# Two-layer encoder with recurrent-attention mixer and routed experts

A Trainium2 kernel in Tile, and a series of changes to it. Each change is traced through the code, then its result is given.

The kernel runs `DEPTH` = 2 layers, each a `mixer` followed by `experts`, and each of these gets its own SBUF and PSUM pools. Weights arrive on `nc.sync` through the 4 slots of tag `w` and, in the experts, 3 more of tag `w2`; the matmuls run on `PE` into PSUM, while `V`, `A` and `G` do the elementwise work. The expert loop takes 16 pairs: `gather` collects tokens with a one-hot matmul, `gate_up` and `down` apply the weights, and `combine` adds a pair's result to `xr` one iteration later, except that pair 2 is added in its own iteration. After pair 2 a conditional block, `overflow()`, treats experts with more than `CH` tokens. Order comes from the recorded accesses of each tile, and a tile holds a slot of its tag from its first write until its last access.

## The inputs

The reference program's inputs, by name, type and shape:

~~~text
x: float32 [1, 256, 1024]
w_in: float32 [2, 1024, 1984]
mu_prev: float32 [2, 960]
mu_next: float32 [2, 960]
pool_w: float32 [2, 4, 64, 64]
pool_scale: float32 [2, 256]
rw_w0: float32 [2, 2, 256]
rw_w_up: float32 [2, 2, 32, 256]
rw_a0: float32 [2, 2, 256]
rw_a_up: float32 [2, 2, 32, 256]
rw_g_up: float32 [2, 64, 256]
rw_k_k: float32 [2, 256]
rw_k_a: float32 [2, 256]
rw_r_k: float32 [2, 4, 64]
rw_gn_g: float32 [2, 256]
rw_gn_b: float32 [2, 256]
q_norm: float32 [2, 64]
k_norm: float32 [2, 64]
w_o: float32 [2, 1024, 1024]
ln1_g: float32 [2, 1024]
ln1_b: float32 [2, 1024]
router_group: float32 [2, 1024, 4]
router_group_b: float32 [2, 4]
router_expert: float32 [2, 1024, 32]
router_expert_b: float32 [2, 32]
exp_gate: float32 [2, 32, 1024, 512]
exp_up: float32 [2, 32, 1024, 512]
exp_down: float32 [2, 32, 512, 1024]
ln2_g: float32 [2, 1024]
ln2_b: float32 [2, 1024]
~~~

## The kernel

This version passes the check below. Parts that the changes do not touch are left out, as marked.

~~~python
import math
from contextlib import ExitStack
import concourse.bass as bass
import concourse.tile as tile
from concourse import mybir
from concourse._compat import with_exitstack
F32 = mybir.dt.float32
I32 = mybir.dt.int32
U32 = mybir.dt.uint32
AF = mybir.ActivationFunctionType
OP = mybir.AluOpType
AX = mybir.AxisListType
DEPTH = 2
T = 256
D = 1024
HD = 64
NE = 32
CH = 64
ALPHA = float((2 * DEPTH) ** 0.25)
KAPPA = math.exp(-0.5)
LN_EPS = 1e-5
GN_EPS = 64e-5
QK_EPS = 1e-6
NCP = 36
C_UP = NCP
C_GUP = C_UP + 512
C_PW = C_GUP + 256
C_RT = C_PW + 128
C_BR = C_RT + 288
C_TOT = C_BR + 36 + 256
K_ID, K_BLK, K_TRI, K_AM = 0, 128, 256, 384
K_LN = K_AM + 256
K_L16 = K_LN + 32
K_I32 = K_L16 + 128
K_BM = K_I32 + 32
K_IOTA = K_BM + 2
K_COS = K_IOTA + 64
K_SIN = K_COS + 128
K_RC = K_SIN + 128
K_TOT = K_RC + 512
RING = 4
RING2 = 3
SETS_SIG = "sigmoid_and_others"
SETS_EXP = "natural_log_exp_and_others"
SETS_SILU = "silu_and_others"
@with_exitstack
def tile_encoder(ctx: ExitStack, tc: tile.TileContext, x_tok, x_t, w_a0, w_a1, w_b0, w_b1, w_o,
                 cols, ln_rows, consts, e_gate, e_up, e_down, out):
    nc = tc.nc
    V, A, G, PE = nc.vector, nc.scalar, nc.gpsimd, nc.tensor
    PSUM = bass.MemoryType.PSUM
    cp = ctx.enter_context(tc.tile_pool(name="const", bufs=1))
    wp = ctx.enter_context(tc.tile_pool(name="ring", bufs=RING))
    xp = ctx.enter_context(tc.tile_pool(name="x", bufs=2))
    ctx.enter_context(tc.manual_schedule())
    def x8(name):
        return xp.tile([128, 2, D], F32, name=name, tag="x8", bufs=2)
    def x8t(name):
        return xp.tile([128, 8, T], F32, name=name, tag="x8", bufs=2)
    def ring(src, n=4096):
        w = wp.tile([128, 4096], F32, name="w", tag="w", bufs=RING)
        nc.sync.dma_start(out=w[:, :n], in_=src)
        return w[:, :n]
    def load_cols(l, eng):
        t_ = cp.tile([128, C_TOT], F32, name="ly", tag="ly", bufs=1)
        eng.dma_start(out=t_, in_=cols[l])
        return t_
    def load_ln(pool, l, n):
        gb = []
        for m in range(2):
            b = pool.tile([128, D], F32, name="lnb", tag="xg", bufs=2)
            nc.sync.dma_start(out=b[0:1], in_=ln_rows[l, n + m:n + m + 1, :])
            gb.append(b)
        return gb
    def spread_ln(gb):
        for b in gb:
            G.partition_broadcast(b, b[0:1])
    xT = x8t("xT")
    nc.scalar.dma_start(out=xT, in_=x_t)
    wa0 = ring(w_a0[0], 8 * 448)
    P = load_cols(0, nc.scalar)
    kc = cp.tile([128, K_TOT], F32, name="kc")
    wa1 = ring(w_a1[0])
    nc.scalar.dma_start(out=kc, in_=consts)
    x = x8("x")
# ... lines 86 to 98 left out
    zero = cp.tile([128, 512], mybir.dt.bfloat16, name="zero")
    G.memset(zero, 0.0)
    eps = cp.tile([128, 6], F32, name="eps")
    for n, v in enumerate((LN_EPS, GN_EPS, QK_EPS, 16.0 * math.log(2.0), -0.5, 1.0)):
        G.memset(eps[:, n:n + 1], v)
    smask = cp.tile([128, 512], F32, name="smask")
    G.memset(smask, 1.0)
    G.memset(smask.rearrange("p (c t) -> p c t", t=64)[:, :, 0:1], 0.0)
    ones = cp.tile([128, 128], F32, name="ones")
    G.memset(ones, 1.0)
    TTf = []
    for d in range(2):
        t_ = cp.tile([128, 8, 64], F32, name=f"TTf{d}")
        G.memset(t_, 0.0)
        TTf.append(t_)
    eye64 = cp.tile([128, 64], F32, name="eye64")
    def clear(ps):
        PE.matmul(ps, lhsT=zero[:, 0:128], rhs=zero, start=True, stop=False, skip_group_check=True)
    def acc(ps, lhsT, rhs):
        PE.matmul(ps, lhsT=lhsT, rhs=rhs, start=False, stop=True, skip_group_check=True)
    def mm(ps, lhsT, rhs, start=True, stop=True, pos=None):
        if pos is None:
            PE.matmul(ps, lhsT=lhsT, rhs=rhs, start=start, stop=stop)
        else:
            PE.matmul(ps, lhsT=lhsT, rhs=rhs, start=start, stop=stop, tile_position=pos)
    def rsqrt_act(dst, src, bias, scale=1.0):
        A.activation(dst, src, AF.Ln, bias=bias, scale=scale)
        A.activation(dst, dst, AF.Exp, scale=-0.5)
    def half(h2):
        return slice(64 * h2, 64 * h2 + 64)
    def quad(q4):
        return slice(32 * q4, 32 * q4 + 32)
    def layer_norm(pool, v, y, gb):
        for i in range(2):
            st = pool.tile([128, 2, 6], F32, name="lnst", tag="lnst", bufs=2)
            for h in range(2):
                V.bn_stats(st[:, h], v[:, i, 512 * h:512 * h + 512])
            mv = pool.tile([128, 4], F32, name="lnmv", tag="lnmv", bufs=2)
            V.bn_aggr(mv[:, 0:2], st)
            V.tensor_scalar(mv[:, 2:3], mv[:, 1:2], LN_EPS, None, op0=OP.add)
            G.tensor_tensor(mv[:, 3:4], mv[:, 2:3], eps[:, 4:5], op=OP.pow)
            V.tensor_scalar(y[:, i], v[:, i], mv[:, 0:1], mv[:, 3:4], op0=OP.subtract, op1=OP.mult)
            V.tensor_mul(y[:, i], y[:, i], gb[0])
            V.tensor_add(y[:, i], y[:, i], gb[1])
    def transpose_x(bank, v, name):
        vt = x8t(name)
        v3 = v.rearrange("p i (c k) -> p i k c", k=8)
        for i in range(2):
            for kp in range(2):
                ps = bank("xtp").rearrange("p (k t) -> p k t", k=4)
                for k in range(4):
                    PE.transpose(ps[:, k], v3[:, i, 4 * kp + k], ident)
                A.copy(vt[:, 4 * kp:4 * kp + 4, 128 * i:128 * i + 128], ps)
        return vt
    def mixer(mix, pr, P, x, xT, wA0, wA1, wB0, wB1, wo):
        def s2(shape, name):
            return mix.tile(shape, F32, name=name, tag="r", bufs=16)
        def s4(shape, name):
            return mix.tile(shape, F32, name=name, tag="s4", bufs=6)
        def s1(shape, name):
            return mix.tile(shape, F32, name=name, tag="s1", bufs=6)
        def c2(shape, name):
            return mix.tile(shape, F32, name=name, tag="c2", bufs=6)
        def tiny(shape, name, bufs=1):
            return mix.tile(shape, F32, name=name, tag=name, bufs=bufs)
        def bank(name):
            return pr.tile([128, 512], F32, name=name, tag="r", bufs=5)
        def bankc(name):
            return pr.tile([128, 512], F32, name=name, tag="c", bufs=3)
        def col(n, rows=128):
            return P[0:rows, n:n + 1]
        def proj(bk, w, off, rows=128):
            ps = bk("pj")[0:rows, 0:256]
            for k in range(8):
                mm(ps, w[:, k, off:off + rows], xT[:, k], start=(k == 0), stop=(k == 7))
            return ps
        c0 = tiny([128, 8], "c0")
        kac = tiny([128, 2], "kac")
        def shift(ps, dst, m, rows=128):
            A.activation(dst, ps, AF.Copy, scale=c0[0:rows, m:m + 1])
            V.scalar_tensor_tensor(dst[:, 1:], ps[:, :T - 1], col(m, rows), dst[:, 1:], op0=OP.mult, op1=OP.add)
            V.scalar_tensor_tensor(dst[:, :T - 1], ps[:, 1:], col(8 + m, rows), dst[:, :T - 1],
                                   op0=OP.mult, op1=OP.add)
        ypl = tiny([128, 2, T], "ypl")
        oT = tiny([128, 4, T], "oT")
        def side():
            PW = T + 16
            dts = []
            for j in range(2):
# ... lines 188 to 195 left out
                if j == 0:
                    G.tensor_tensor(sbb[64:128, 8:8 + T], sa[64:128, 7:7 + T], sa[64:128, 9:9 + T], op=OP.add)
                    G.tensor_copy(sbb[0:64, 8:8 + T], sa[0:64, 8:8 + T])
                else:
                    G.tensor_tensor(sbb[:, 2:PW - 1], sa[:, 1:PW - 2], sa[:, 3:PW], op=OP.add)
                    G.tensor_tensor(sa[:, 4:PW - 3], sbb[:, 2:PW - 5], sbb[:, 6:PW - 1], op=OP.add)
# ... lines 202 to 209 left out
            def trig(tab, n, name):
                t_ = tiny([128, 2, 64], name)
                G.tensor_tensor(t_, tab, qn_b[:, n:n + 1].to_broadcast([128, 2, 64]), op=OP.mult)
                return t_
            gck, gsk, gcq, gsq = trig(cosc, 2, "gck"), trig(sinc, 3, "gsk"), trig(cosc, 0, "gcq"), trig(sinc, 1, "gsq")
            def rope(ps, nh, gc, gs, i, name):
                p4 = ps.rearrange("p (h d) -> p h d", h=nh)
                o = c2([128, nh, 64], name)
                t2 = c2([128, nh, 64], name + "t")
                V.tensor_tensor(o, p4, gc[:, i:i + 1].to_broadcast([128, nh, 64]), op=OP.mult)
                for hf in range(2):
                    V.tensor_tensor(t2[:, :, 32 * hf:32 * hf + 32], p4[:, :, 32 - 32 * hf:64 - 32 * hf],
                                    gs[:, i:i + 1, 32 * hf:32 * hf + 32].to_broadcast([128, nh, 32]), op=OP.mult)
                G.tensor_tensor(o, o, t2, op=OP.add)
                return o
            def rms(ps, nh, name):
                sq_ = c2([128, nh, 64], name + "q")
                A.activation(sq_.rearrange("p h d -> p (h d)"), ps, AF.Square)
                ss = tiny([128, nh], name + "s", 2)
                V.tensor_reduce(ss, sq_, axis=AX.X, op=OP.add)
                rsqrt_act(ss, ss, eps[:, 2:3], scale=1.0 / HD)
                return ss
            kT = tiny([128, T], "kT")
            qT = tiny([128, 4, T], "qT")
# ... lines 234 to 246 left out
            def q_tr(i):
                pt = bankc("pqt")
                for a in range(4):
                    PE.transpose(pt[:, 128 * a:128 * a + 128], qrs[i][:, 128 * a:128 * a + 128], ident)
                A.copy(qT[:, :, 128 * i:128 * i + 128], pt.rearrange("p (a t) -> p a t", a=4))
            for i in range(2):
# ... lines 253 to 261 left out
                if i == 0:
# ... lines 263 to 265 left out
                    A.copy(kT, pkt[:, 0:256])
                else:
                    q_tr(0)
                yield
            for j in range(2):
                ps = bankc("pl")
                for g in range(2):
                    mm(ps[half(g), 0:T], P[half(g), C_PW + 64 * j:C_PW + 64 * j + 64], dts[j][half(g)])
                A.activation(ypl[:, j], ps[:, 0:T], AF.Copy, scale=col(34 + j))
            q_tr(1)
            yield
            def scores(a, u):
# ... lines 278 to 280 left out
                mx = tiny([128, 4], "mx", 2)
                V.tensor_reduce(mx[:, 0:2], ps, axis=AX.X, op=OP.max)
                sm = tiny([128, 2], "sm", 2)
                pr_ = c2([128, 2, T], "pr")
                for i in range(2):
                    r_ = rq[i][:, 2 * a + u:2 * a + u + 1]
                    V.scalar_tensor_tensor(mx[:, 2 + i:3 + i], mx[:, i:i + 1], -1.0, r_, op0=OP.mult, op1=OP.mult)
                    A.activation(pr_[:, i], ps[:, i], AF.Exp, scale=r_, bias=mx[:, 2 + i:3 + i],
                                 accum_out=sm[:, i:i + 1])
                return pr_, sm
            def norm_t(pr_, sm):
                V.reciprocal(sm, sm)
                for i in range(2):
                    V.tensor_scalar(pr_[:, i], pr_[:, i], sm[:, i:i + 1], None, op0=OP.mult)
                pt = bankc("ptp").rearrange("p (s t) -> p s t", s=2)
                for s in range(2):
                    for i in range(2):
                        PE.transpose(pt[:, s, 128 * i:128 * i + 128], pr_[:, i, 128 * s:128 * s + 128], ident)
                pT = c2([128, 2, T], "pT")
                A.copy(pT, pt)
                return pT
            def pv(a, pts):
                po = bankc("po")
                for s in range(2):
                    for u in range(2):
                        mm(po[half(u), 0:T], Va[:, s, 64 * u:64 * u + 64], pts[u][:, s], start=(s == 0), stop=(s == 1))
                A.copy(oT[:, a], po[:, 0:T])
            yT = [ypl[:, 0], ypl[:, 1]] + [oT[:, a] for a in range(4)]
            prev, pts = None, []
            for a in range(4):
                for u in range(2):
                    cur = scores(a, u)
                    if prev is not None:
                        pts.append(norm_t(*prev))
                    if len(pts) == 2:
                        pv(a - 1, pts)
                        pts = []
                    prev = cur
                    yield
            pts.append(norm_t(*prev))
            yield
            pv(3, pts)
            for i in range(2):
                for h in range(2):
                    ps = bankc("wo")
                    for k in range(6):
                        mm(ps, yT[k][:, 128 * i:128 * i + 128], wo[h][:, k], start=(k == 0), stop=(k == 5))
                        if k == 2:
                            yield
                    o_ = x[:, i, 512 * h:512 * h + 512]
                    V.scalar_tensor_tensor(o_, o_, ALPHA, ps, op0=OP.mult, op1=OP.add)
                    yield
        gen = side()
        state = [0]
        def fill(n=1):
            for _ in range(n):
                if next(gen, gen) is gen:
                    return
                state[0] += 1
        V.tensor_scalar(c0, P[:, 0:8], -1.0, 1.0, op0=OP.mult, op1=OP.add)
        V.tensor_sub(c0, c0, P[:, 8:16])
        V.tensor_scalar(kac, P[:, 26:28], -1.0, 1.0, op0=OP.mult, op1=OP.add)
        wdad = s1([128, T], "wdad")
        shift(proj(bank, wA0, 0), wdad, 0)
        gd = s1([64, T], "gd")
        shift(proj(bank, wA0, 128, 64), gd, 1, 64)
        tw = s1([128, T], "tw")
        A.activation(tw[0:64], wdad[0:64], AF.Tanh)
        A.copy(tw[64:128], wdad[64:128])
        sgd = s1([64, T], "sgd")
        A.activation(sgd, gd, AF.Sigmoid)
        kf = s2([128, 2, T], "kf")
        pk = [proj(bank, wA0, 192 + 128 * j) for j in range(2)]
        sga = []
        for q in range(4):
            ps = bank("up").rearrange("p (j t) -> p j t", j=2)
            kd, d = q // 2, q % 2
            for j in range(2):
                o = C_UP + 256 * d + 128 * j
                mm(ps[:, j], P[half(kd), o:o + 128], tw[half(kd)])
            s = s2([128, 2, T], f"sga{q}")
            for j in range(2):
                A.activation(s[:, j], ps[:, j], AF.Sigmoid, bias=col(16 + 2 * q + j))
            sga.append(s)
            if q == 0:
                kk = s2([128, 2, T], "kk")
                for j in range(2):
                    shift(pk[j], kf[:, j], 2 + j)
                    V.tensor_scalar(kk[:, j], kf[:, j], col(24 + j), None, op0=OP.mult)
        psg = bank("gg").rearrange("p (j t) -> p j t", j=2)
        for j in range(2):
            mm(psg[:, j], P[0:64, C_GUP + 128 * j:C_GUP + 128 * j + 128], sgd)
        sq = s2([128, 512], "sq")
        kkf = kk.rearrange("p j t -> p (j t)")
        A.activation(sq, kkf, AF.Square)
        pss = bank("pss")
        mm(pss, blk, sq)
        A.preload_act_table_set(SETS_EXP)
        rn = s2([128, 512], "rn")
        ss_ = s2([128, 512], "ss")
        V.tensor_scalar(ss_, pss, 1e-24, None, op0=OP.max)
        pin, pex, pinv, pall = [], [], [], []
        for d in range(2):
            L = sga[d].rearrange("p j t -> p (j t)")
            if d == 0:
                V.tensor_tensor_scan(L, smask, L, 0.0, op0=OP.mult, op1=OP.add)
            else:
                V.tensor_tensor_scan(L[:, ::-1], smask, L[:, ::-1], 0.0, op0=OP.mult, op1=OP.add)
            L3 = L.rearrange("p (c t) -> p c t", t=64)
            Pp = mix.tile([128, 8, 65], F32, name="Pp", tag="Pp", bufs=2)
            o = 1 - d
            G.memset(Pp[:, :, 64 * d:64 * d + 1], 1.0)
            A.activation(Pp[:, :, o:o + 64], L3, AF.Exp, scale=-KAPPA)
            Pi = s2([128, 2, T], "Pi")
            A.activation(Pi.rearrange("p j t -> p (j t)"), L, AF.Exp, scale=KAPPA)
            if d == 0:
                A.activation(rn, ss_, AF.Ln, scale=float(2.0 ** 32))
                A.activation(rn, rn, AF.Exp, scale=-0.5, bias=eps[:, 3:4])
                A.activation(sq, rn, AF.Square)
            pa = tiny([128, 8], f"pall{d}")
            G.tensor_copy(pa, Pp[:, :, 64 * (1 - d)])
            pall.append(pa.rearrange("p (j c) -> p j c", j=2))
            pin.append(Pp[:, :, o:o + 64])
            pex.append(Pp[:, :, d:d + 64])
            pinv.append(Pi)
        gg = s2([128, 2, T], "gg_s")
        A.copy(gg, psg)
        rf = s2([128, 2, T], "rf")
        vf = s2([128, 2, T], "vf")
        for j in range(2):
            shift(proj(bank, wA1, 128 * j), rf[:, j], 4 + j)
        V.scalar_tensor_tensor(sq, sq, -0.5, ss_, op0=OP.mult, op1=OP.mult)
        V.scalar_tensor_tensor(rn, sq, 1.5, rn, op0=OP.add, op1=OP.mult)
        V.tensor_mul(kkf, kkf, rn)
        ch4 = "p j (c t) -> p (j c) t"
        ZR = [s4([128, 2, 2, T], "zr") for d in range(2)]
        Bt, Kt, khl = [], [], []
        for d in range(2):
            a = sga[2 + d]
            kh = s2([128, 2, T], "kh")
            for j in range(2):
                V.tensor_scalar(kh[:, j], a[:, j], col(26 + j), kac[:, j:j + 1], op0=OP.mult, op1=OP.add)
            V.tensor_tensor(ZR[d][:, 0].rearrange(ch4, t=64), kk.rearrange(ch4, t=64), pex[d], op=OP.mult)
            V.tensor_mul(a, kk, a)
            V.tensor_mul(a, a, pinv[d])
            Bt.append(a)
            G.tensor_tensor(ZR[d][:, 1].rearrange(ch4, t=64), rf.rearrange(ch4, t=64), pin[d], op=OP.mult)
            khl.append(kh)
        for d in range(2):
            G.tensor_tensor(khl[d], khl[d], kf, op=OP.mult)
            kt = s2([128, 2, T], "kt")
            G.tensor_tensor(kt, khl[d], pinv[d], op=OP.mult)
            Kt.append(kt)
        pv_ = [proj(bank, wA1, 256 + 128 * j) for j in range(2)]
        for j in range(2):
            shift(pv_[j], vf[:, j], 6 + j)
        khs = khl[0]
        G.tensor_tensor(khs, khs, khl[1], op=OP.add)
        G.tensor_tensor(khs, khs, rf, op=OP.mult)
        for j in range(2):
            G.tensor_scalar(khs[:, j], khs[:, j], col(28 + j), None, op0=OP.mult)
        psb = bank("psb")
        mm(psb, blk, khs.rearrange("p j t -> p (j t)"))
        bon = s2([128, 512], "bon")
        V.tensor_mul(bon, psb, vf.rearrange("p j t -> p (j t)"))
        def q_of(q):
            return q // 4, (q // 2) % 2, q % 2
        lp = []
        for hh in range(2):
            ps = bank("lp")[:, 0:256].rearrange("p (d q t) -> p d q t", d=2, q=4)
            for d in range(2):
                for q in range(4):
                    jh, i = q // 2, q % 2
                    for qd in range(4):
                        t0 = 128 * i + 32 * qd
                        z = ZR[d][half(hh), 0, jh, t0:t0 + 32]
                        b = Bt[d][half(hh), jh, t0:t0 + 32]
                        mm(ps[quad(qd), d, q], z if d == 0 else b, b if d == 0 else z, pos=(64 * hh, 32 * qd))
            lp.append(ps)
        xc = s2([128, 2, 2, 4, 32], "xc")
        for hh in range(2):
            V.tensor_tensor(xc[:, :, hh], lp[hh],
                            lmask.rearrange("p (d q t) -> p d q t", d=1, q=1).to_broadcast([128, 2, 4, 32]), op=OP.mult)
        lo = s2([128, 16, 2, 16], "lo")
        V.transpose(lo.rearrange("p s b r -> p s (b r)"),
                    xc.rearrange("p d h q (b s) -> p s b (d h q)", b=2))
        Tl, nMp = tiny([128, 272], "Tl"), tiny([128, 272], "nMp")
        def rc(t_):
            return t_[:, 0:256].rearrange("p (r c) -> p c r", c=16)
        V.tensor_tensor(rc(nMp), lo[:, :, 0], lo[:, :, 1], op=OP.add)
        V.tensor_tensor(rc(Tl), lo[:, :, 0], lo[:, :, 1], op=OP.add)
        V.memset(Tl.rearrange("p (a b) -> p a b", b=17)[:, :, 0:1], 1.0)
        def blkv(t_, m, lo_r, lo_c):
            n = 8 // m
            v_ = t_.rearrange("p (n e) -> p n e", n=n)[:, :, 16 * lo_r:16 * (lo_r + m)]
            return v_.rearrange("p n (r c) -> p n r c", c=16)[:, :, :, lo_c:lo_c + m]
        def lane_steps():
            for m in (2, 4, 8):
                n = 8 // m
                X = tiny([128, 64], "lx")[:, 0:n * m * m].rearrange("p (n i j) -> p n i j", n=n, i=m)
                for step in range(2):
                    pd = tiny([128, 512], "lprod")[:, 0:n * m * m * m]
                    pd = pd.rearrange("p (n i j k) -> p n i j k", n=n, i=m, j=m)
                    if step == 0:
                        a_, b_, o_ = blkv(nMp, m, m, 0), blkv(Tl, m, 0, 0), X
                    else:
                        a_, b_, o_ = blkv(Tl, m, m, m), X, blkv(Tl, m, m, 0)
                    b_ = b_.rearrange("p n k j -> p n j k")
# ... lines 489 to 498 left out
        def chunk_prod(src, d, hh, at):
            ps = bank("ap").rearrange("p (q t) -> p q t", q=4)
            for q in range(4):
                jh, i = q // 2, q % 2
                for par in range(2):
                    t0 = 128 * i + 64 * par
                    mm(ps[half(par), q].rearrange("p (a t) -> p a t", a=2), src[half(hh), jh, t0:t0 + 64],
                       ZR[d][half(hh), :, jh, t0:t0 + 64])
            V.tensor_tensor(at[:, hh].rearrange("p q a t -> p q (a t)"), ps, mb[d], op=OP.mult)
        def to_tok(view, name):
            ps = bank("tk").rearrange("p (i n) -> p i n", i=2)
            for j in range(2):
                for i in range(2):
                    PE.transpose(ps[:, i, 128 * j:128 * j + 128], view(j, i), ident)
            o = s2([128, 2, 256], name)
            A.copy(o, ps)
            return o
        fill(1)
        for d in range(2):
            at = s4([128, 2, 4, 2, 64], "ATb")
            for hh in range(2):
                chunk_prod(Bt[d], d, hh, at)
                next(lanes, None)
                fill(1 if d else 0)
            ATb[d] = at.rearrange("p h q a t -> p (h q) a t")
        Vn = to_tok(lambda j, i: vf[:, j, 128 * i:128 * i + 128], "Vn")
# ... lines 525 to 535 left out
        TA = s2([128, 16, 2, 16], "TA")
        TB = s2([128, 16, 2, 16], "TB")
        V.transpose(TA.rearrange("p q b c -> p c b q"), Tp.rearrange("p c b r -> p c (b r)"))
        V.transpose(TB.rearrange("p q b c -> p c b q"), Tp.rearrange("p c b r -> p r b c"))
        TA = TA.rearrange("p q b c -> p q (b c)")
        TB = TB.rearrange("p q b c -> p q (b c)")
        TNc = [TA[:, 0:8], TB[:, 8:16]]
        TTc = [TB[:, 0:8], TA[:, 8:16]]
        def nat(tile_, q, par):
            hh, jh, i = q_of(q)
            return tile_[half(par), i, 128 * jh + 64 * hh:128 * jh + 64 * hh + 64]
        def bank8(name):
            return bank(name).rearrange("p (q t) -> p q t", q=8)
        def b8(ap, n=64):
            return ap.rearrange("p (q t) -> p q t", q=1).to_broadcast([128, 8, n])
# ... lines 551 to 562 left out
        def bank32(name):
            return bank(name)[:, 0:256].rearrange("p (q t) -> p q t", q=8)
        def each32(ps, lhs, rhs):
            for q in range(8):
                for qd in range(4):
                    mm(ps[quad(qd), q], lhs(q, qd), rhs(q, qd), pos=(32 * qd, 32 * qd))
# ... lines 569 to 610 left out
        for d in range(2):
# ... lines 612 to 617 left out
            for par in range(2):
                sq_ = 2 * par + d
                A.activation(TTf[d][quad(sq_), :, 32 * (1 - d):32 * (1 - d) + 32], ps[quad(sq_)], AF.Copy, scale=-1.0)
        fill(1)
        Gn, W2, HT, St = [], [], [], []
# ... lines 623 to 631 left out
        for d in range(2):
# ... lines 633 to 636 left out
            w2 = s2([128, 8, 64], "W2")
            A.activation(w2, ps, AF.Copy, scale=-1.0)
            W2.append(w2)
        order = [[0, 1, 2, 3], [3, 2, 1, 0]]
        IN, PJ = [], []
# ... lines 642 to 645 left out
        for d in range(2):
            for par in range(2):
                nn = 1 if par else 2
                cs = [2 * i + par for i in range(2) if 2 * i + par != order[d][0]]
                p1 = bank("nh").rearrange("p (j c t) -> p j c t", j=2, t=64)
# ... lines 651 to 680 left out
        def chain(s):
            for d in range(2):
                c = order[d][s]
                ps = bank("st").rearrange("p (j t) -> p j t", t=64)
                for jh in range(2):
                    for hh in range(2):
                        mm(ps[half(hh), jh], IN[d][half(hh), jh, c % 2], St[d][c][half(hh), jh])
                sn = tiny([128, 2, 64], "Sn", 4)
                for jh in range(2):
                    V.scalar_tensor_tensor(sn[:, jh], ps[:, jh], pall[d][:, jh, c:c + 1], PJ[d][:, jh, c],
                                           op0=OP.mult, op1=OP.add)
                St[d][order[d][s + 1]] = sn
        wkv = s2([128, 2, 4, 64], "wkv")
        def local_out(par):
            p1 = bank("ya").rearrange("p (j i t) -> p j i t", j=2, t=64)
            clear(p1.rearrange("p j c t -> p (j c t)"))
            for d in range(2):
                for jh in range(2):
                    for i in range(2):
                        for hh in range(2):
                            q = 4 * hh + 2 * jh + i
                            acc(p1[half(hh), jh, i], nat(Vn, q, par), ATk[d][half(par), q, 1])
                            acc(p1[half(hh), jh, i], W2[d][half(par), q], ATb[d][half(par), q, 1])
            A.copy(wkv.rearrange("p j (i r) t -> p j i r t", r=2)[:, :, :, par], p1[:, :, 0:2])
# ... lines 705 to 722 left out
        sq2 = s2([128, 512], "sq2")
        A.activation(sq2, cen, AF.Square)
        fill(2)
        psv = bank("gv")
        mm(psv, blk, sq2)
        rs = s2([128, 512], "grs")
        rsqrt_act(rs, psv, eps[:, 1:2], scale=1.0 / HD)
        V.tensor_mul(cen, cen, rs)
        yrw = s2([128, 2, T], "yrw")
# ... lines 732 to 746 left out
    def experts(mo, pm, l, P, xa):
        def s2(shape, name, bufs):
            return mo.tile(shape, F32, name=name, tag=name, bufs=bufs)
        def tiny(shape, name, dt=F32, bufs=2):
            return mo.tile(shape, dt, name=name, tag=name, bufs=bufs)
        def bank(name, tag="a"):
            return pm.tile([128, 512], F32, name=name, tag=tag, bufs=2)
        nload = [0]
        def load(src):
            n = nload[0] % (RING + RING2)
            nload[0] += 1
            if RING - 1 <= n < RING - 1 + RING2:
                w = mo.tile([128, 4096], F32, name="w2", tag="w2", bufs=RING2)
                nc.sync.dma_start(out=w, in_=src)
                return w
            return ring(src)
        NPAIR = NE // 2
        def load_pair(p):
            g = [load(e_gate[l, 2 * p + a]).rearrange("p (k n) -> p k n", k=8) for a in range(2)]
            u = [load(e_up[l, 2 * p + a]).rearrange("p (k n) -> p k n", k=8) for a in range(2)]
            dn = [load(e_down[l, 2 * p + a]).rearrange("p (k n) -> p k n", k=4) for a in range(2)]
            return g, u, dn
# ... lines 769 to 771 left out
        x1 = mo.tile([128, 2, D], F32, name="x1", tag="x1", bufs=1)
# ... lines 773 to 780 left out
        for i in range(2):
# ... lines 782 to 789 left out
            g8 = tiny([128, 8], "g8", bufs=2)
            V.max(g8, gl)
            gi = tiny([128, 8], "gi", U32, bufs=2)
            V.max_index(gi, g8, gl)
# ... lines 794 to 807 left out
            for n in range(2):
                e8 = tiny([128, 8], f"e8{n}", bufs=2)
                V.max(e8, el)
                ei = tiny([128, 8], f"ei{n}", U32, bufs=2)
                V.max_index(ei, e8, el)
# ... lines 813 to 835 left out
        cm = tiny([128, 1], "cm", bufs=1)
        V.tensor_reduce(cm, slot.rearrange("p i e -> p (i e)"), axis=AX.X, op=OP.max)
        pcm = bank("pcm")
        PE.transpose(pcm[0:1, 0:128], cm, ident)
        cnt = tiny([1, 1], "cnt", I32, bufs=1)
        cnf = tiny([1, 1], "cnf", bufs=1)
        V.tensor_reduce(cnf, pcm[0:1, 0:128], axis=AX.X, op=OP.max)
        V.tensor_copy(cnt, cnf)
        A.preload_act_table_set(SETS_SILU)
# ... lines 845 to 848 left out
        def gather(slots, gates):
            oh = s2([128, 2, 2, 64], "OH", 2)
            io = iota.rearrange("p (a b s) -> p a b s", a=1, b=1).to_broadcast([128, 2, 2, 64])
            def bc(ap):
                return ap.rearrange("p i (a s) -> p i a s", s=1).to_broadcast([128, 2, 2, 64])
            V.tensor_tensor(oh, io, bc(slots), op=OP.is_equal)
            ohg = s2([128, 2, 128], "OHg", 2)
            V.tensor_tensor(ohg.rearrange("p i (a s) -> p i a s", a=2), oh, bc(gates), op=OP.mult)
            xg = s2([128, 8, 128], "xg", 2)
            for h in range(2):
                ps = bank("xg").rearrange("p (k s) -> p k s", k=4)
                for k in range(4):
                    for i in range(2):
                        mm(ps[:, k], x1k[:, i, 4 * h + k], oh[:, i].rearrange("p a s -> p (a s)"),
                           start=(i == 0), stop=(i == 1))
                A.copy(xg[:, 4 * h:4 * h + 4], ps)
            pt = bank("oht")
            for i in range(2):
                PE.transpose(pt[:, 128 * i:128 * i + 128], ohg[:, i], ident)
            oht = s2([128, T], "OHT", 2)
            A.copy(oht, pt[:, 0:T])
            return xg, oht
        def gate_up(xg, wg, wu):
            ps_g, ps_u = bank("pg", "gu"), bank("pu", "gu")
            for ps, w in ((ps_g, wg), (ps_u, wu)):
                for k in range(8):
                    wk_ = [w(a, k) for a in range(2)]
                    for a in range(2):
                        mm(ps[half(a)], xg[:, k, 64 * a:64 * a + 64], wk_[a], start=(k == 0), stop=(k == 7))
            h_ = s2([128, 512], "h", 2)
            A.activation(h_, ps_g, AF.Silu)
            V.tensor_mul(h_, h_, ps_u)
            return h_
        def down(h_, wd):
            h3 = h_.rearrange("p (c k) -> p k c", k=4)
            pt = bank("pht")
            for k in range(4):
                PE.transpose(pt[:, 128 * k:128 * k + 128], h3[:, k], ident)
            hT = s2([128, 4, 128], "hT", 2)
            V.tensor_copy(hT, pt.rearrange("p (k s) -> p k s", k=4))
            y = s2([128, D], "y", 2)
            for hf in range(2):
                ps = bank("py", "y")
                for k in range(4):
                    wk_ = [wd(a, k, hf) for a in range(2)]
                    for a in range(2):
                        mm(ps[half(a)], hT[:, k, 64 * a:64 * a + 64], wk_[a], start=(k == 0), stop=(k == 3))
                A.copy(y[:, 512 * hf:512 * hf + 512], ps)
            return y
        def combine(oht, y):
            for hf in range(2):
                for i in range(2):
                    ps = bank("pc", "c")
                    mm(ps, oht[:, 128 * i:128 * i + 128], y[:, 512 * hf:512 * hf + 512])
                    o_ = xr[:, i, 512 * hf:512 * hf + 512]
                    V.tensor_add(o_, o_, ps)
        def pair_sl(p):
            return slot[:, :, 2 * p:2 * p + 2], gate[:, :, 2 * p:2 * p + 2]
        def overflow():
            cv = nc.values_load(cnt[0:1, 0:1], min_val=0, max_val=T)
            with tc.If(cv > CH):
                sl = tiny([128, 2, NE], "osl", bufs=1)
                gt = tiny([128, 2, NE], "ogt", bufs=1)
                tmp = tiny([128, 2, NE], "otm", bufs=1)
                V.tensor_copy(sl, slot)
                V.tensor_copy(gt, gate)
                with tc.For_i(0, T // CH - 1, 1):
                    V.tensor_scalar(sl, sl, float(CH), None, op0=OP.subtract)
                    with tc.For_i(0, NPAIR, 1) as pi:
                        def wt(src, a, lo, ncol=512):
                            t_ = s2([128, 512], "ow", 2)
                            v_ = src[l].rearrange("(q a) p n -> a q p n", a=2)[a]
                            v_ = v_[bass.ds(pi, 1)].rearrange("o p n -> (o p) n")
                            nc.sync.dma_start(out=t_, in_=v_[:, lo:lo + ncol])
                            return t_
                        xg, oht = gather(sl[:, :, 0:2], gt[:, :, 0:2])
                        h_ = gate_up(xg, lambda a, k: wt(e_gate, a, 512 * k), lambda a, k: wt(e_up, a, 512 * k))
                        combine(oht, down(h_, lambda a, k, hf: wt(e_down, a, 1024 * k + 512 * hf)))
                        for z in (sl, gt):
                            V.tensor_copy(tmp[:, :, 0:NE - 2], z[:, :, 2:NE])
                            V.tensor_copy(tmp[:, :, NE - 2:NE], z[:, :, 0:2])
                            V.tensor_copy(z, tmp)
        xgs = {0: gather(*pair_sl(0))}
        done = None
        for p in range(NPAIR):
            if p + 1 < NPAIR:
                wts[p + 1] = load_pair(p + 1)
            g, u, dn = wts.pop(p)
            xg, oht = xgs.pop(p)
            h_ = gate_up(xg, lambda a, k: g[a][:, k], lambda a, k: u[a][:, k])
            if done is not None:
                combine(*done)
            if p + 1 < NPAIR:
                xgs[p + 1] = gather(*pair_sl(p + 1))
            done = oht, down(h_, lambda a, k, hf: dn[a][:, k, 512 * hf:512 * hf + 512])
            if p == 2:
                combine(*done)
                done = None
                overflow()
        nxt = None
        if l + 1 < DEPTH:
            nxt = [load_cols(l + 1, nc.sync), ring(w_a0[l + 1], 8 * 448), ring(w_a1[l + 1])]
            A.preload_act_table_set(SETS_SIG)
        gb = load_ln(mo, l, 2)
        spread_ln(gb)
        combine(*done)
        xn = x8("xn")
        layer_norm(mo, xr, xn, gb)
        xTn = transpose_x(bank, xn, "xTn") if l + 1 < DEPTH else None
        return xn, xTn, nxt
    def mixer_weights(l, a0, a1):
        w = [a0, a1, ring(w_b0[l]), ring(w_b1[l])]
        w = [t_.rearrange("p (k n) -> p k n", k=8) for t_ in w]
        return w + [[ring(w_o[l, h]).rearrange("p (k n) -> p k n", k=8) for h in range(2)]]
    nc.scalar.dma_start(out=x, in_=x_tok)
    V.tensor_copy(eye64[0:64, :], ident[0:64, 0:64])
    V.tensor_copy(eye64[64:128, :], ident[64:128, 64:128])
    w = mixer_weights(0, wa0, wa1)
    for l in range(DEPTH):
        with tc.tile_pool(name=f"mix{l}", bufs=1) as mix, tc.tile_pool(name=f"pr{l}", bufs=1, space=PSUM) as pr:
            mixer(mix, pr, P, x, xT, *w)
        with tc.tile_pool(name=f"moe{l}", bufs=1) as mo, tc.tile_pool(name=f"pm{l}", bufs=1, space=PSUM) as pm:
            x, xT, nxt = experts(mo, pm, l, P, x)
        if nxt:
            P, w = nxt[0], mixer_weights(l + 1, *nxt[1:])
    nc.sync.dma_start(out=out, in_=x)
def _consts():
    import numpy as np
    f = np.float32
    k = np.zeros((128, K_TOT), f)
    p = np.arange(128)
    s = p % 64
    k[:, K_ID:K_ID + 128] = np.eye(128)
    k[:, K_BLK:K_BLK + 128] = (p[:, None] // 64) == (p[None] // 64)
    k[:, K_TRI:K_TRI + 128] = p[:, None] < p[None]
    t = np.arange(64)
    for d in range(2):
        gt = (t[None] > s[:, None]) if d == 0 else (t[None] < s[:, None])
        ge = (t[None] >= s[:, None]) if d == 0 else (t[None] <= s[:, None])
        k[:, K_AM + 128 * d:K_AM + 128 * d + 64] = gt
        k[:, K_AM + 128 * d + 64:K_AM + 128 * d + 128] = ge
        same = (s[:, None] // 32) == (t[None] // 32)
        hs, ht = (s[:, None] // 16) % 2, (t[None] // 16) % 2
        k[:, K_L16 + 64 * d:K_L16 + 64 * d + 64] = same & (hs == d) & (ht == 1 - d)
    a, b = (p % 32)[:, None], np.arange(32)[None]
    k[:, K_LN:K_LN + 32] = -((a > b) & (a // 16 == b // 16)).astype(f)
    k[:, K_I32:K_I32 + 32] = a == b
    k[:, K_BM] = (p // 16) % 2 == 0
    k[:, K_BM + 1] = (p // 16) % 2 == 1
    k[:, K_IOTA:K_IOTA + 64] = np.arange(1, 65)
    tok = np.arange(T)
    half = HD // 2
    inv = (f(10000.0) ** (-np.arange(0, half, 2, dtype=f) / f(half))).astype(f)
    ar = (tok // 64).astype(f)[:, None] * inv
    ac = (tok % 64).astype(f)[:, None] * inv
    ang = np.concatenate([ar, ac, ar, ac], -1).astype(f)
    cos, sin = np.cos(ang).astype(f), np.sin(ang).astype(f)
    sin[:, 0:32] *= -1
    k[:, K_COS:K_COS + 128] = cos.reshape(2, 128, 64).transpose(1, 0, 2).reshape(128, 128)
    k[:, K_SIN:K_SIN + 128] = sin.reshape(2, 128, 64).transpose(1, 0, 2).reshape(128, 128)
    rc = np.zeros((256, T), f)
    for g, w in enumerate((2, 4, 8, 16)):
        lo, hi = np.clip(tok - w // 2, 0, T), np.clip(tok + w - w // 2, 0, T)
        rc[64 * g:64 * g + 64] = f(1.0) / (hi - lo).astype(f)
    k[:, K_RC:K_RC + 512] = rc.reshape(2, 128, T).transpose(1, 0, 2).reshape(128, 512)
    return k
def _layout(inp):
    import numpy as np
    f = np.float32
    g = {n: np.asarray(v) for n, v in inp.items()}
    L = DEPTH
    hp = np.r_[0:16, 32:48, 16:32, 48:64]
    hr = np.r_[hp[32:], hp[:32]]
    pool = np.arange(256)
    rw = 256
    r, k, v = rw + np.arange(256), rw + 256 + np.arange(256), rw + 512 + np.arange(256)
    wdad, gd = rw + 768 + np.arange(128), rw + 896 + np.arange(64)
    at = 256 + 960
    qo = np.concatenate([at + h * 64 + hp for h in (0, 4, 1, 5, 2, 6, 3, 7)])
    ko = np.concatenate([at + 512 + h * 64 + hp for h in range(2)])
    vo = at + 640 + np.arange(128)
    def win(c):
        return np.ascontiguousarray(g["w_in"][:, :, c].reshape(L, 128, 8 * len(c)))
    d = {}
    d["x_tok"] = np.ascontiguousarray(g["x"][0].reshape(2, 128, D).transpose(1, 0, 2))
    d["x_t"] = np.ascontiguousarray(g["x"][0].T.reshape(128, 8, T))
    d["w_a0"] = win(np.concatenate([wdad, gd, k]))
    d["w_a1"] = win(np.concatenate([r, v]))
    d["w_b0"] = win(np.concatenate([pool, ko, vo]))
    d["w_b1"] = win(qo)
    perm = np.concatenate([np.arange(256)] + [512 + h * 64 + np.arange(64) for h in (0, 4, 1, 5, 2, 6, 3, 7)]
                          + [256 + np.arange(256)])
    wo = g["w_o"][:, perm].reshape(L, 8, 128, 2, 512).transpose(0, 3, 2, 1, 4)
    d["w_o"] = np.ascontiguousarray(wo.reshape(L, 2, 128, 4096))
    c = np.zeros((L, 128, C_TOT), f)
    mt = [wdad - rw, gd - rw, (k - rw)[:128], (k - rw)[128:], (r - rw)[:128], (r - rw)[128:], (v - rw)[:128], (v - rw)[128:]]
    for m, ix in enumerate(mt):
        c[:, :len(ix), m] = g["mu_prev"][:, ix]
        c[:, :len(ix), 8 + m] = g["mu_next"][:, ix]
    def two(o, a):
        c[:, :, o:o + 2] = a.reshape(L, 2, 128).transpose(0, 2, 1)
# ... lines 1050 to 1075 left out
def kernel(**inputs):
# ... lines 1077 to 1081 left out
    for name, a in _layout(inputs).items():
        arrays[f"in_{name}_dram"] = a
        args.append(nc.dram_tensor(f"in_{name}_dram", a.shape, F32, kind="ExternalInput").ap())
    o = nc.dram_tensor("out_0_dram", (1, T, D), F32, kind="ExternalOutput").ap()
# ... lines 1086 to 1091 left out
~~~

## The check

Each version is built for the chip and then run in the instruction-level simulator with its race detector on. The run must end, and the outputs must be finite and agree with the reference within bounds. A version can fail by a data race (a PSUM bank conflict among them), a semaphore race, a deadlock, NaN or inf, wrong values, a read of memory that it has not written, or a refusal by the build. The simulator fills memory that was never written with NaN and refuses most reads of bytes that still belong to an earlier tile. Tile gives a tile its slot at its first write; tiles of one tag take their slots in the order in which the code first writes them, while other ready work may be reordered; a deadlock over slots is found when the kernel is built.

## Change 1, to the kernel above

~~~diff
--- before.py
+++ after.py
@@ -377,8 +377,7 @@
         mm(pss, blk, sq)
         A.preload_act_table_set(SETS_EXP)
         rn = s2([128, 512], "rn")
-        ss_ = s2([128, 512], "ss")
-        V.tensor_scalar(ss_, pss, 1e-24, None, op0=OP.max)
+        V.tensor_scalar(rn, pss, 1e-24, None, op0=OP.max)
         pin, pex, pinv, pall = [], [], [], []
         for d in range(2):
             L = sga[d].rearrange("p j t -> p (j t)")
@@ -394,9 +393,8 @@
             Pi = s2([128, 2, T], "Pi")
             A.activation(Pi.rearrange("p j t -> p (j t)"), L, AF.Exp, scale=KAPPA)
             if d == 0:
-                A.activation(rn, ss_, AF.Ln, scale=float(2.0 ** 32))
+                A.activation(rn, rn, AF.Ln, scale=float(2.0 ** 32))
                 A.activation(rn, rn, AF.Exp, scale=-0.5, bias=eps[:, 3:4])
-                A.activation(sq, rn, AF.Square)
             pa = tiny([128, 8], f"pall{d}")
             G.tensor_copy(pa, Pp[:, :, 64 * (1 - d)])
             pall.append(pa.rearrange("p (j c) -> p j c", j=2))
@@ -409,8 +407,6 @@
         vf = s2([128, 2, T], "vf")
         for j in range(2):
             shift(proj(bank, wA1, 128 * j), rf[:, j], 4 + j)
-        V.scalar_tensor_tensor(sq, sq, -0.5, ss_, op0=OP.mult, op1=OP.mult)
-        V.scalar_tensor_tensor(rn, sq, 1.5, rn, op0=OP.add, op1=OP.mult)
         V.tensor_mul(kkf, kkf, rn)
         ch4 = "p j (c t) -> p (j c) t"
         ZR = [s4([128, 2, 2, T], "zr") for d in range(2)]
@@ -942,12 +938,10 @@
                 xgs[p + 1] = gather(*pair_sl(p + 1))
             done = oht, down(h_, lambda a, k, hf: dn[a][:, k, 512 * hf:512 * hf + 512])
             if p == 2:
-                combine(*done)
-                done = None
                 overflow()
         nxt = None
         if l + 1 < DEPTH:
-            nxt = [load_cols(l + 1, nc.sync), ring(w_a0[l + 1], 8 * 448), ring(w_a1[l + 1])]
+            nxt = [load_cols(l + 1, nc.sync)] + mixer_weights(l + 1)
             A.preload_act_table_set(SETS_SIG)
         gb = load_ln(mo, l, 2)
         spread_ln(gb)
@@ -956,8 +950,9 @@
         layer_norm(mo, xr, xn, gb)
         xTn = transpose_x(bank, xn, "xTn") if l + 1 < DEPTH else None
         return xn, xTn, nxt
-    def mixer_weights(l, a0, a1):
-        w = [a0, a1, ring(w_b0[l]), ring(w_b1[l])]
+    def mixer_weights(l, a0=None, a1=None):
+        w = [a0 if a0 is not None else ring(w_a0[l], 8 * 448), a1 if a1 is not None else ring(w_a1[l]),
+             ring(w_b0[l]), ring(w_b1[l])]
         w = [t_.rearrange("p (k n) -> p k n", k=8) for t_ in w]
         return w + [[ring(w_o[l, h]).rearrange("p (k n) -> p k n", k=8) for h in range(2)]]
     nc.scalar.dma_start(out=x, in_=x_tok)
@@ -970,7 +965,7 @@
         with tc.tile_pool(name=f"moe{l}", bufs=1) as mo, tc.tile_pool(name=f"pm{l}", bufs=1, space=PSUM) as pm:
             x, xT, nxt = experts(mo, pm, l, P, x)
         if nxt:
-            P, w = nxt[0], mixer_weights(l + 1, *nxt[1:])
+            P, w = nxt[0], nxt[1:]
     nc.sync.dma_start(out=out, in_=x)
 def _consts():
     import numpy as np
~~~

The change drops the refinement of `rn` and the `ss_` buffer, drops the `combine` before `overflow()`, and issues all six `mixer_weights(l + 1)` loads before `load_ln`. Two things are to be checked: whether `overflow()` can get its `OHT` slot while `done` and `xgs[3]` are outstanding, and whether the `w_o` loads can get `ring` slots without `load_ln` depending on the next mixer.

`oht = s2([128, T], "OHT", 2)` gives tag `OHT` two slots, and a slot comes free after the four matmuls of `combine` have read its tile. In iteration `p == 2` the call `combine(*done)` consumes pair 1's tile, `gather(*pair_sl(p + 1))` writes pair 3's, and `done` keeps pair 2's. Both slots are held when `overflow()` opens `with tc.If(cv > CH):`, one scheduled unit whose `gather` first writes a third `OHT` tile.

Pair 2's tile is read by `combine(*done)` of iteration 3, coded after the unit. Its `pc` tiles of tag `c` follow those of the unit's own `combine`, and its additions follow the unit's additions to `xr`. The unit waits for a slot, the slot for that `combine`, and that `combine` for the unit. Pair 3's tile is read later still.

The six weight loads are a second fault: four fill `RING`, and the first `w_o` load stands on `nc.sync` ahead of `load_ln`, which the next mixer's `xT` needs. They come after the whole pair loop, so the unit is met first.

Verdict: it deadlocks.

Result: the version deadlocked.

~~~text
DeadlockException: Deadlock detected!
Tile OHT_2301 (needed by I-2242, BassTileConditionalBlock from kernel.py::905) is waiting for a slot of tag 'OHT' (without tag= or offset=, a tile's tag is its name) of pool 'moe0' (bufs=2); all of that tag's slots are held by OHT_2079, OHT_2198.
If the tiles on a line above must be live at the same time, raise bufs= for their tag or give some of them another tag.
  line 1082, in kernel: with tile.TileContext(nc) as tc:
~~~

## Change 2, to the kernel above

~~~diff
--- before.py
+++ after.py
@@ -377,8 +377,7 @@
         mm(pss, blk, sq)
         A.preload_act_table_set(SETS_EXP)
         rn = s2([128, 512], "rn")
-        ss_ = s2([128, 512], "ss")
-        V.tensor_scalar(ss_, pss, 1e-24, None, op0=OP.max)
+        V.tensor_scalar(rn, pss, 1e-24, None, op0=OP.max)
         pin, pex, pinv, pall = [], [], [], []
         for d in range(2):
             L = sga[d].rearrange("p j t -> p (j t)")
@@ -394,9 +393,8 @@
             Pi = s2([128, 2, T], "Pi")
             A.activation(Pi.rearrange("p j t -> p (j t)"), L, AF.Exp, scale=KAPPA)
             if d == 0:
-                A.activation(rn, ss_, AF.Ln, scale=float(2.0 ** 32))
+                A.activation(rn, rn, AF.Ln, scale=float(2.0 ** 32))
                 A.activation(rn, rn, AF.Exp, scale=-0.5, bias=eps[:, 3:4])
-                A.activation(sq, rn, AF.Square)
             pa = tiny([128, 8], f"pall{d}")
             G.tensor_copy(pa, Pp[:, :, 64 * (1 - d)])
             pall.append(pa.rearrange("p (j c) -> p j c", j=2))
@@ -409,8 +407,6 @@
         vf = s2([128, 2, T], "vf")
         for j in range(2):
             shift(proj(bank, wA1, 128 * j), rf[:, j], 4 + j)
-        V.scalar_tensor_tensor(sq, sq, -0.5, ss_, op0=OP.mult, op1=OP.mult)
-        V.scalar_tensor_tensor(rn, sq, 1.5, rn, op0=OP.add, op1=OP.mult)
         V.tensor_mul(kkf, kkf, rn)
         ch4 = "p j (c t) -> p (j c) t"
         ZR = [s4([128, 2, 2, T], "zr") for d in range(2)]
~~~

The change removes `ss_` and the refinement step, so `rn` takes the clamped `pss` directly and goes through Ln and Exp in place. Two things are to be checked: whether `rn` from Ln and Exp alone normalises `kkf` within the bounds, and whether tag `r` still finds its 16 slots in order with `rn` first written before `Pi` and `ss_` gone.

`pss` holds the sum of squares s per block of 64, and `V.tensor_scalar(rn, pss, 1e-24, None, op0=OP.max)` writes all of `rn` before the Ln reads it in place. Ln with scale 2^32, then Exp with scale -0.5 and bias `eps[:, 3:4]` = 16 ln 2, gives s^-0.5: the factors 2^-16 and 2^16 cancel. The floor becomes 4.3e-15, a normal float32. The removed step turned a relative error e into about 1.5 e². The Trainium skill's "ScalarE: Activation LUTs" measures Exp at up to 165 ULP for inputs in [1,2), about 2e-5 relative, so `kkf` is still scaled by the same function, with an error of about that size from Exp. `rsqrt_act` uses the same pair of Ln and Exp without a refinement.

In tag `r` the first writes run `sga0`, `kf`, `kk`, three more `sga`, `sq`, `rn`, two `Pi`, `gg_s`, `rf`, two `kh`, two `kt`: sixteen tiles for sixteen slots. `vf` is the seventeenth. Before it, `mm(pss, blk, sq)` has finished with `sq`, `V.tensor_mul(kkf, kkf, rn)` with `rn`, and the exponentials with `sga[0]` and `sga[1]`. Each of these releases depends on earlier lines only, so no wait closes on itself. Later tiles of the tag have one tile fewer ahead of them than before, and no earlier tile is released later.

Verdict: it passes the check.

Result: the version passed the check.

## Change 3, to the kernel above

~~~diff
--- before.py
+++ after.py
@@ -409,8 +409,6 @@
         vf = s2([128, 2, T], "vf")
         for j in range(2):
             shift(proj(bank, wA1, 128 * j), rf[:, j], 4 + j)
-        V.scalar_tensor_tensor(sq, sq, -0.5, ss_, op0=OP.mult, op1=OP.mult)
-        V.scalar_tensor_tensor(rn, sq, 1.5, rn, op0=OP.add, op1=OP.mult)
         V.tensor_mul(kkf, kkf, rn)
         ch4 = "p j (c t) -> p (j c) t"
         ZR = [s4([128, 2, 2, T], "zr") for d in range(2)]
~~~

The change deletes the two vector instructions that refine `rn` from `sq` and `ss_`, leaving every earlier instruction in place. Two things are to be checked: whether the slots of `sq` and `ss_` in tag `r` are released only after their remaining accesses, and whether `rn` as the Exp leaves it is accurate enough for `kkf` and all that is computed from it.

`sq` is written from `kkf`, read by `mm(pss, blk, sq)`, and written again by `A.activation(sq, rn, AF.Square)`. `ss_` is written by the clamp and read by `A.activation(rn, ss_, AF.Ln, scale=float(2.0 ** 32))`. The two deleted lines wrote only `sq` and `rn`, both already placed, so the order of first writes in tag `r` is untouched: `sq` is the 7th tile, `ss_` the 8th, `rn` the 10th, the first `kt` the 16th. The 17th, the second `kt`, needs a release; `ss_`, `sq`, `sga[0]` and `sga[1]` all have their final accesses on earlier lines. The last Square leaves a value without a reader, which costs time and changes nothing.

`rn` leaves the Exp as exp(-0.5 ln(2^32 s) + 16 ln 2) = s^-0.5, with s clamped at 1e-24. The deleted pair computed rn(1.5 - 0.5 s rn²), a Newton step towards that same value. The 165 ULP measured for Exp amount to about 2e-5 relative, and `rsqrt_act` uses the same pair of Ln and Exp without a refinement. `kkf` keeps its direction in each block of 64, and its length is 1 up to errors of that size, which `ZR` and `Bt` then carry as factors.

Verdict: it passes the check.

Result: the version passed the check.

## Change 4, on top of change 2

~~~diff
--- before.py
+++ after.py
@@ -943,7 +943,7 @@
                 overflow()
         nxt = None
         if l + 1 < DEPTH:
-            nxt = [load_cols(l + 1, nc.sync), ring(w_a0[l + 1], 8 * 448), ring(w_a1[l + 1])]
+            nxt = [load_cols(l + 1, nc.sync)] + mixer_weights(l + 1)
             A.preload_act_table_set(SETS_SIG)
         gb = load_ln(mo, l, 2)
         spread_ln(gb)
@@ -952,8 +952,9 @@
         layer_norm(mo, xr, xn, gb)
         xTn = transpose_x(bank, xn, "xTn") if l + 1 < DEPTH else None
         return xn, xTn, nxt
-    def mixer_weights(l, a0, a1):
-        w = [a0, a1, ring(w_b0[l]), ring(w_b1[l])]
+    def mixer_weights(l, a0=None, a1=None):
+        w = [a0 if a0 is not None else ring(w_a0[l], 8 * 448), a1 if a1 is not None else ring(w_a1[l]),
+             ring(w_b0[l]), ring(w_b1[l])]
         w = [t_.rearrange("p (k n) -> p k n", k=8) for t_ in w]
         return w + [[ring(w_o[l, h]).rearrange("p (k n) -> p k n", k=8) for h in range(2)]]
     nc.scalar.dma_start(out=x, in_=x_tok)
@@ -966,7 +967,7 @@
         with tc.tile_pool(name=f"moe{l}", bufs=1) as mo, tc.tile_pool(name=f"pm{l}", bufs=1, space=PSUM) as pm:
             x, xT, nxt = experts(mo, pm, l, P, x)
         if nxt:
-            P, w = nxt[0], mixer_weights(l + 1, *nxt[1:])
+            P, w = nxt[0], nxt[1:]
     nc.sync.dma_start(out=out, in_=x)
 def _consts():
     import numpy as np
~~~

The change moves the `w_b0`, `w_b1` and `w_o` loads of the next layer into `experts`, ahead of `load_ln`, and passes the finished list to `mixer`. Two things are to be checked: whether `nxt[1:]` matches the five weight arguments of `mixer`, and whether six `ring` loads over `RING` slots can complete without the sync-queue loads of `load_ln` waiting on the next mixer.

`mixer_weights` returns four rearranged tiles and one list of two `w_o` tiles, five entries; with the columns in `nxt[0]`, `nxt[1:]` is `wA0, wA1, wB0, wB1, wo`, as `mixer` takes them.

All six loads use tag `w`, and `RING` is 4. Pair 15's weights are read by `gate_up` and `down` on earlier lines, so `w_a0`, `w_a1`, `w_b0` and `w_b1` get the four slots. The fifth load, the first `w_o`, needs one of these back, and its holders are read only by the next layer's `mixer`, first in `shift(proj(bank, wA0, 0), wdad, 0)`.

That projection reads `xT`, which `transpose_x` makes from `xn`; `layer_norm` makes `xn` using `gb`, and `load_ln` fetches `gb` on `nc.sync`, coded after the six loads. Under `tc.manual_schedule()`, whose name says that the order is the author's, that stream keeps the code's order, and by the Trainium skill's "DMA: Bandwidth & Descriptors" a DMA's wait happens on the issuing sequencer. So `w_o` waits for the mixer, the mixer for `xT`, `xT` for `gb`, and `gb` stands behind `w_o`. The circle is closed.

Verdict: it deadlocks.

Result: the version deadlocked.

~~~text
DeadlockException: Deadlock detected!
Tile w_3997 (needed by I-3998, InstDMACopy from kernel.py::62) is waiting for a slot of tag 'w' (without tag= or offset=, a tile's tag is its name) of pool 'ring' (bufs=4); all of that tag's slots are held by w_3989, w_3991, w_3993, w_3995.
If the tiles on a line above must be live at the same time, raise bufs= for their tag or give some of them another tag.
  line 1084, in kernel: with tile.TileContext(nc) as tc:
~~~

## Change 5, on top of change 3

~~~diff
--- before.py
+++ after.py
@@ -394,9 +394,8 @@
             Pi = s2([128, 2, T], "Pi")
             A.activation(Pi.rearrange("p j t -> p (j t)"), L, AF.Exp, scale=KAPPA)
             if d == 0:
-                A.activation(rn, ss_, AF.Ln, scale=float(2.0 ** 32))
+                A.activation(rn, rn, AF.Ln, scale=float(2.0 ** 32))
                 A.activation(rn, rn, AF.Exp, scale=-0.5, bias=eps[:, 3:4])
-                A.activation(sq, rn, AF.Square)
             pa = tiny([128, 8], f"pall{d}")
             G.tensor_copy(pa, Pp[:, :, 64 * (1 - d)])
             pall.append(pa.rearrange("p (j c) -> p j c", j=2))
~~~

The change makes the Ln activation read `rn` instead of `ss_` and removes the Square of `rn` into `sq`. Two things are to be checked: whether `rn` holds the clamped `pss` when the Ln reads it, and whether tag `r` hands out and releases its slots in order given the remaining accesses of `ss_`, `sq` and `rn`.

`V.tensor_scalar(ss_, pss, 1e-24, None, op0=OP.max)` is still the instruction that clamps `pss`, and it writes `ss_`. `rn = s2([128, 512], "rn")` names a tile and writes nothing. The next line with `rn` is the new `A.activation(rn, rn, AF.Ln, scale=float(2.0 ** 32))`, which reads all 512 columns on 128 partitions. In the version it starts from the Ln read `ss_`, so its write of `rn` came before any read. Now the first access of `rn` is a read, and no write precedes it.

The slots raise no obstacle. In tag `r`, `sq` is the 7th tile, `ss_` the 8th, the first `Pi` the 9th and `rn` the 10th of sixteen slots, so the Ln finds room for its output. `sq` ends with the read in `mm(pss, blk, sq)`, and `ss_` ends with its own clamp, read by nothing.

`rn` therefore has a slot but no contents when the Ln reads it, and the simulator stops there. On a chip the result would be wrong too: the Ln would take the logarithm of stray bytes and multiply `kkf` by the result.

Verdict: it reads memory that it has not written, or goes out of bounds.

Result: the version read memory that it had not written, or went out of bounds.

~~~text
RuntimeError: Attempt to read data for sbuf tensor rn_212 (id: 38) accessed memory that's uninitialized
~~~

## Change 6, to the kernel above

~~~diff
--- before.py
+++ after.py
@@ -942,8 +942,6 @@
                 xgs[p + 1] = gather(*pair_sl(p + 1))
             done = oht, down(h_, lambda a, k, hf: dn[a][:, k, 512 * hf:512 * hf + 512])
             if p == 2:
-                combine(*done)
-                done = None
                 overflow()
         nxt = None
         if l + 1 < DEPTH:
~~~

The change removes the `combine(*done)` and the reset of `done` before `overflow()`, so that pair is combined in the next loop iteration. Two things are to be checked: whether each pair's result is added to `xr` exactly once, and whether `gather` and `down` inside `overflow()` can get `OHT` and `y` slots while `done` and `xgs[3]` hold theirs.

Without the reset, `done` keeps pair 2 until iteration 3, where `if done is not None:` leads to `combine(*done)`; `done` is then replaced by pair 3. Each pair is thus passed to `combine` once, pair 15 by the call after the loop, so the sums into `xr` are counted correctly.

Tag `y` has two slots: pair 1's `y` was consumed earlier in iteration 2 and pair 2's is in `done`, so one is free for the `down` inside `overflow()`. Tag `OHT` also has two. One holds pair 2's tile, in `done`; the other holds pair 3's, written by `gather` a few lines before and kept in `xgs[3]`. The `gather` inside `with tc.If(cv > CH):` needs a third.

The conditional block is placed as a whole and waits for that slot. The earlier of the two holders is released by iteration 3's `combine`, whose `V.tensor_add(o_, o_, ps)` must follow the block's own additions to `xr` and whose `pc` tiles come after the block's in tag `c`. The block waits for that `combine`, and that `combine` waits for the block, with zero `OHT` slots left.

Verdict: it deadlocks.

Result: the version deadlocked.

~~~text
DeadlockException: Deadlock detected!
Tile OHT_2305 (needed by I-2246, BassTileConditionalBlock from kernel.py::909) is waiting for a slot of tag 'OHT' (without tag= or offset=, a tile's tag is its name) of pool 'moe0' (bufs=2); all of that tag's slots are held by OHT_2083, OHT_2202.
If the tiles on a line above must be live at the same time, raise bufs= for their tag or give some of them another tag.
  line 1085, in kernel: with tile.TileContext(nc) as tc:
~~~
